# A change to a kernel

A Trainium2 kernel in Tile. Each change is traced through the code before it is run; then its result is given, and at the end why.

## The inputs

From the reference program:

~~~python
D_MODEL = 1024
BATCH = 1
SEQ = 512
DEPTH = 1
CHUNK = 64
S5_WIDTH = 512
S5_GROUP = 16
S5_GROUPS = S5_WIDTH // S5_GROUP
S5_STATE = 64
DT_MIN = 1e-3
DT_MAX = 1e-1
MLA_HEADS = 8
QK_NOPE = 64
QK_ROPE = 32
V_HEAD = 64
Q_LORA = 384
KV_LORA = 256
ROPE_THETA = 10000.0
Q_BLOCK = 128
SGU_WIDTH = 512
SGU_GROUPS = 4
SGU_CHUNK = 128
N_BRANCH = 3
BRANCH_WIDTH = 512
FF_HIDDEN = -(-8 * D_MODEL // (3 * 256)) * 256
DEEPNORM_ALPHA = (2 * DEPTH) ** 0.25
DEEPNORM_BETA = (8 * DEPTH) ** -0.25
LN_EPS = 1e-5
RMS_EPS = 1e-6
NEG_INF = -1e30
IN_WIDTHS = (S5_WIDTH, Q_LORA, KV_LORA, QK_ROPE, SGU_WIDTH, SGU_WIDTH, N_BRANCH * D_MODEL)
IN_OFFSETS = tuple(int(o) for o in np.cumsum(IN_WIDTHS)[:-1])
IN_WIDTH = sum(IN_WIDTHS)
_first_inputs = first_inputs
_narrow_inputs = first_inputs
DEPTH_2 = 2
N_MIXERS = 2
N_ATTN_LAYERS = (DEPTH_2 + 1) // 2
N_MLSTM_LAYERS = DEPTH_2 // 2
DIL_CONFIGS = ((128, 1), (512, 4), (2048, 16))
N_GROUPS = len(DIL_CONFIGS)
ATTN_HEADS = 8
def setup_inputs(seed=0):
    out = dict(first_inputs(seed))
    for name, value in second_inputs(seed + 1).items():
        if name != "x":
            out[name + "_2"] = value
    return out
def setup_inputs(seed=0):
    import zlib
    import numpy as np
    out = dict(_drawn_inputs(seed))
    spreads = {}
    factors = {'s5_b_glu': 8.0,
     'attn_norm_2': 8.0,
     'attn_w_in_2': 8.0,
     'attn_w_out_2': 8.0,
     'mlstm_norm_2': 64.0,
     'mlstm_w_in_2': 64.0,
     'mlstm_conv_w_2': 200.0,
     'mlstm_conv_b_2': 200.0,
     'mlstm_ig_bias_2': 200.0,
     'mlstm_fg_bias_2': 200.0,
     'mlstm_head_gain_2': 200.0,
     'mlstm_w_out_2': 64.0,
     'ffn_norm_2': 8.0,
     'ffn_w_in_2': 8.0,
     'ffn_w_out_2': 8.0}
    for name, (base, spread) in spreads.items():
        noise = np.random.default_rng([zlib.crc32(name.encode()), seed]).standard_normal(out[name].shape)
        drawn = base * np.exp(spread * noise) if base else spread * noise
        out[name] = jnp.asarray(drawn.astype(out[name].dtype))
    for name, factor in factors.items():
        out[name] = (out[name] * factor).astype(out[name].dtype)
    return out
~~~

## The kernel

This version passes the check below. Parts that the changes do not touch are left out, as marked.

~~~python
import math
import numpy as np
import concourse.bass as bass
import concourse.tile as tile
from concourse import mybir
from concourse.masks import make_identity
F32 = mybir.dt.float32
F32R = mybir.dt.float32r
I32 = mybir.dt.int32
AF = mybir.ActivationFunctionType
ALU = mybir.AluOpType
AX = mybir.AxisListType
P = 128
T = 512
# ... lines 15 to 18 left out
NEG = -1e30
ALPHA = 2.0 ** 0.25
MAGIC = 12582912.0
# ... lines 22 to 33 left out
class Bg:
    def __init__(self, gen, rate=1.0, delay=0.0):
        self.gen = gen
        self.delay = delay
        self.every = 1.0 / rate
        self.at = None
        self.done = False
    def one(self):
        if not self.done:
            try:
                return next(self.gen)
            except StopIteration:
                self.done = True
    def steps(self, now):
        if self.at is None:
            self.at = now + self.delay
        n = 0
        while not self.done and self.at <= now:
            n += 1
            self.at += self.every
        return n
    def hold(self, now, lag):
        if lag:
            self.at = max(self.at, now + lag)
    def finish(self):
        while not self.done:
            self.one()
class Lin:
    keep = 0
    def __init__(self, w, K, groups, kind, kt, k0=0, rot=0):
# ... lines 64 to 69 left out
        self.k0 = k0
# ... lines 71 to 73 left out
        for gi, ents in enumerate(self.groups):
# ... lines 75 to 89 left out
    def __init__(self, tiles, interleaved=False):
        self.tiles = tiles
# ... lines 92 to 125 left out
    def tile(self, t, evac):
        ready = self.clock + self.LAT
        def add(fn, deps, *engines):
            x = Task(t, fn, deps, *engines)
            self.todo.append(x)
            return x
        first = Task(t, None, ())
        first.end = ready
        self.make(t, evac, first, add)
        self.left[t] = sum(x.tile == t for x in self.todo)
        self.evacs += [x for x in self.todo if x.deps[0] is first]
# ... lines 137 to 171 left out
        while any(x.end is None for x in self.evacs):
# ... lines 173 to 180 left out
class Core:
    NPG = 36
# ... lines 183 to 203 left out
    def page(self, shape=None, dt=F32, name="pg"):
        return self.pg.tile(list(shape or [P, 1024]), dt, tag="pg", name=self.nm(name))
    def split_page(self, name="hl", w=512):
        return self.page([P, 2, w], F32R, name)
    def xtile(self, name="xT"):
        return self.xp.tile([P, 4, 2, T], F32R, tag="xT", name=self.nm(name))
    def t2(self, w=512, dt=F32, name="t2"):
        return self.tp.tile([P, 520], dt, tag="t2", name=self.nm(name))[:, :w]
    def small(self, shape, dt=F32, name="s", tag=None, bufs=None):
        return self.sm.tile(list(shape), dt, tag=tag or name, name=self.nm(name), bufs=bufs)
    def ps(self, name="ps"):
        return self.pp.tile([P, 512], F32, tag="ps", name=self.nm(name), bufs=8)
    def split(self, hi, lo, src, hi_eng="act", lo_eng="dve", half=False, later=None):
        nc = self.nc
        if half:
            nc.scalar.activation(hi, src, AF.Copy, scale=0.5)
            nc.vector.scalar_tensor_tensor(lo, src, 0.5, hi.bitcast(F32), op0=ALU.mult, op1=ALU.subtract)
            return
        if hi_eng == "act":
            nc.scalar.copy(hi, src)
        elif hi_eng == "dve":
            nc.vector.tensor_copy(hi, src)
        else:
            nc.gpsimd.tensor_copy(hi, src)
        eng = nc.vector if lo_eng == "dve" else nc.gpsimd
        f = lambda: eng.tensor_tensor(lo, src, hi.bitcast(F32), op=ALU.subtract)
        if later is None:
            f()
        else:
            later.append(f)
    def mm3(self, out, a, b, start, stop):
        nc = self.nc
        nc.tensor.matmul(out, a[0], b[0], start=start, stop=False)
        nc.tensor.matmul(out, a[0], b[1], start=False, stop=False)
        nc.tensor.matmul(out, a[1], b[0], start=False, stop=stop)
# ... lines 239 to 347 left out
        for gi in range(first, len(lin.groups)):
# ... lines 349 to 364 left out
        for gi, ents in enumerate(lin.groups):
# ... lines 366 to 467 left out
        it = self.small([P, n], I32, "rq_i", tag=f"rq_i{n}", bufs=2)[:p]
        y = self.small([P, n], F32, "rq_y", tag=f"rq_y{n}", bufs=8)[:p]
        t = self.small([P, n], F32, "rq_t", tag=f"rq_t{n}", bufs=2)[:p]
        self.nc.vector.tensor_scalar(it, ms.bitcast(I32), 1, None, op0=ALU.logical_shift_right)
# ... lines 472 to 485 left out
        for _ in range(3):
# ... lines 487 to 496 left out
        cs = [1.0]
        for _ in range(3):
# ... lines 499 to 529 left out
    def fm_tasks(self, add, src, t, xts, deps, order="same"):
# ... lines 531 to 545 left out
        nc.scalar.activation(junk, src, AF.Square, accum_out=ss)
# ... lines 547 to 586 left out
    def bcast_row(self, row, width, name="bc", page=None):
        pg = page if page is not None else self.page(name=name)
        self.nc.sync.dma_start(pg[:, :width], row.unsqueeze(0).to_broadcast([P, width]))
        return pg
    def dump(self, name, ap):
        if self.dbg and name in self.dbg:
            self.nc.sync.dma_start(self.dbg[name], ap)
    def fm_pe(self, src, nk=KD):
        res = []
        for k0 in range(0, nk, 4):
# ... lines 597 to 601 left out
    def fm_split(self, pss, tiles, t, order="same", hi_eng="act", later=None):
        for ps, x in zip(pss, tiles):
# ... lines 604 to 616 left out
        self.ident = self.cp.tile([P, P], F32, name="ident")
# ... lines 618 to 624 left out
        self.magic = self.cp.tile([P, 1], F32, name="magic")
        nc.gpsimd.memset(self.magic, MAGIC)
    def run(self):
        tc = self.tc
        with tc.tile_pool(name="cp", bufs=1) as self.cp, tc.tile_pool(
            name="sm", bufs=2
        ) as self.sm, tc.tile_pool(name="tp", bufs=self.NT2) as self.tp, tc.tile_pool(
            name="pp", bufs=1, space=bass.MemoryType.PSUM
        ) as self.pp, tc.tile_pool(name="dr", bufs=1, space=bass.MemoryType.DRAM) as self.dr, tc.tile_pool(
            name="xp", bufs=2
        ) as self.xp, tc.tile_pool(name="pg", bufs=self.NPG) as self.pg:
# ... lines 636 to 694 left out
    def resid(self, lin, xT, h, gain, first, post=None, stats=None, tail=2):
        nc = self.nc
        late = lambda gi: post and (lin.keep or gi == len(lin.groups) - 1)
        def ev(gi, t, ps):
            cs = slice(gi * 512, gi * 512 + 512)
# ... lines 700 to 742 left out
    def rms_norm(self, h, g, then):
# ... lines 744 to 750 left out
        def tasks(t, evac, first, add):
            box = {}
            def norm(c):
                if c == 0:
                    box["x"] = self.page(name="xn")
                cs = slice(c * 512, c * 512 + 512)
# ... lines 757 to 768 left out
class Block1(Core):
    ROT = [(p + 16) % 32 for p in range(32)]
    def ada_cond(self):
# ... lines 772 to 774 left out
        cs = self.small([8, P], name="csil", bufs=1)
        nc.scalar.activation(cs, craw, AF.Silu)
        ps = self.ps("ct")
# ... lines 778 to 780 left out
    def first_input(self):
        nc = self.nc
        self.ada_cond()
        H = D // 2
# ... lines 785 to 796 left out
        xp = [self.page([P, 2, 512], name="xf") for _ in range(4)]
        xf = [xp[k // 2][:, k % 2, :] for k in range(KD)]
        ws = {}
        for half in range(2):
            hs = slice(half * H, half * H + H)
# ... lines 802 to 838 left out
        def modulate(half, src, beside):
            xt = xts[half]
            for k in range(4):
                sh, sc = (cols[half][:, 2 * k + j : 2 * k + j + 1] for j in range(2))
# ... lines 843 to 855 left out
        src = [turn(k) for k in range(4)]
# ... lines 857 to 873 left out
    def ada_gen(self, j, plus_one, dst, ahead=2, dma=None, eng=None):
# ... lines 875 to 898 left out
        pss = []
# ... lines 900 to 913 left out
    def ada_rows(self, parts, fused):
# ... lines 915 to 925 left out
        for i, (j, plus, row) in enumerate(parts):
# ... lines 927 to 940 left out
            pss = [self.ps("adac") for _ in range(2)]
# ... lines 942 to 954 left out
        for i, src in enumerate((sc, sh, self.ins["ln1_g"], self.ins["ln1_b"])):
# ... lines 956 to 965 left out
    def vec_cols(self):
        nc = self.nc
        rows = self.small([40, P], name="vrows", bufs=1)
        b = self.ins["b_in"][0]
        at = 0
        for src in (b[0:512], b[1184:1696], b[2208:5280], self.ins["s5_d"][0], self.ins["s5_b_glu"][0]):
            m = src.shape[0] // P
            nc.gpsimd.dma_start(rows[at : at + m, :], src.rearrange("(m p) -> m p", p=P))
            at += m
        yield
        ps = self.ps("vc")
        nc.tensor.transpose(ps[:, :40], rows, self.ident[:40, :40])
        self.vc = self.cp.tile([P, 40], F32, name="vcols")
        nc.vector.tensor_copy(self.vc, ps[:, :40])
        for sl in (slice(8, 32), slice(36, 40)):
            nc.vector.tensor_scalar(self.vc[:, sl], self.vc[:, sl], 0.5, None, op0=ALU.mult)
    def s5_params(self):
# ... lines 983 to 991 left out
        ld = self.small([16, 2], name="s5ld", bufs=1)
        nc.sync.dma_start(ld, ins["s5_log_dt"][0].rearrange("(i g) -> i g", g=2))
        bp = self.page([P, 4, 256], name="s5b")
        br, bi, t0, t1 = (bp[:, i, :].rearrange("p (i c) -> p i c", i=16) for i in range(4))
# ... lines 996 to 1020 stand in the diff
        def g3(ap):
            return ap.rearrange("i (g s) -> i g s", g=2)
        def tt(a, b, op):
            o = new()
            nc.vector.tensor_tensor(o, a, b, op=op)
            return o
# ... lines 1027 to 1029 left out
        mag = new()
        nc.scalar.activation(mag, x, AF.Exp)
# ... lines 1032 to 1038 left out
        sn, cn = new(), new()
        self.sincos(r, 0, 16, P, sn, cn)
        l2 = tt(lr, lr, ALU.mult)
        i2 = tt(li, li, ALU.mult)
# ... lines 1043 to 1048 stand in the diff
        aim = tt(mag, sn, ALU.mult)
        am1 = new()
        nc.vector.tensor_scalar(am1, are, 1.0, None, op0=ALU.subtract)
        a = tt(am1, lr, ALU.mult)
        b = tt(aim, li, ALU.mult)
        nc.vector.tensor_tensor(a, a, b, op=ALU.add)
        nc.vector.tensor_tensor(a, a, rden, op=ALU.mult)
        fre = a
        nc.vector.tensor_tensor(b, aim, lr, op=ALU.mult)
        nc.vector.tensor_tensor(am1, am1, li, op=ALU.mult)
        nc.vector.tensor_tensor(b, b, am1, op=ALU.subtract)
        nc.vector.tensor_tensor(b, b, rden, op=ALU.mult)
        fim = b
# ... lines 1062 to 1066 left out
        nc.vector.tensor_copy(uh, u)
        fh = new()
        nc.vector.tensor_copy(fh, uh.bitcast(F32))
        for part in pi_parts(TWO_PI, (12, 24)):
# ... lines 1071 to 1083 stand in the diff
        nc.vector.tensor_tensor(t0, fr, br, op=ALU.mult)
        nc.vector.tensor_tensor(t1, fi, bi, op=ALU.mult)
        nc.vector.tensor_tensor(t0, t0, t1, op=ALU.subtract)
# ... lines 1087 to 1252 stand in the diff
        nc.sync.dma_start(wr, self.ins["sgu_w_s"][0].rearrange("g i j -> i g j"))
        nc.gpsimd.memset(wr[0:64, :, 64:128], 0.0)
        yield
        ps = self.ps("sgut")
        for g in range(4):
            nc.tensor.transpose(ps[:, g * P : g * P + P], wr[:, g, :], self.ident)
        self.sguT = self.page(name="sguT")[:, :512]
        yield
        nc.scalar.copy(self.sguT, ps)
        yield
    def mla_tab(self):
        self.tab1 = yield from self.rope_tables(self.iota_t[64:96], 64, self.ins["freq1"], "tab1")
        yield
    def sgu_gen(self, sv, su):
        nc = self.nc
        gb = self.page(name="sgb")
        nc.sync.dma_start(gb[:, 0:512], self.ins["sgu_ln_g"][0].unsqueeze(0).to_broadcast([P, 512]))
        nc.sync.dma_start(gb[:, 512:1024], self.ins["sgu_ln_b"][0].unsqueeze(0).to_broadcast([P, 512]))
        sgub = self.page([P, 512], name="sgub")
        nc.sync.dma_start(
            sgub, self.ins["sgu_b_s"][0].rearrange("g i -> (g i)").unsqueeze(0).to_broadcast([P, 512])
# ... lines 1274 to 1307 left out
    def rope_tables(self, pos, p0, freqs, cname, copies=1):
# ... lines 1309 to 1320 left out
        tab = self.page([P, 2, T], name=cname)
# ... lines 1322 to 1324 left out
    def rope_fm(self, dst, src, tab, p0, pool=True):
        nc = self.nc
        sl = slice(p0, p0 + 32)
        sh = self.t2(name="rsh")
# ... lines 1329 to 1355 left out
        for lst, base, nk in ((cqT, 0, 3), (ckvT, 672, 2)):
            for k in range(nk):
                ps = self.ps("cT")
# ... lines 1359 to 1367 left out
        ps = self.ps("kpeT")
# ... lines 1369 to 1375 left out
    def mla_gen(self, prep, res):
# ... lines 1377 to 1431 left out
        scale = f32(96 ** -0.5)
        qts, qps, ups, ss_, sm_, pr_, pt_, pts_, ops_ = {}, {}, {}, {}, {}, {}, {}, {}, {}
        kts = lambda h: kps[h // 2 % 2][:96, h % 2, :]
        def up_pe(h):
# ... lines 1436 to 1438 left out
            for k in range(3):
                cs = slice(192 * k + 96 * e, 192 * k + 96 * e + 96)
                self.mm3(q[:96], (hi[:, cs], lo[:, cs]), (cqT[k][:, 0, :], cqT[k][:, 1, :]), k == 0, k == 2)
            kp = None
            if e == 0:
                kp = self.ps("mk")
                for k in range(2):
                    cs = slice(576 + 128 * k, 704 + 128 * k)
# ... lines 1447 to 1561 left out
        for i, pg in enumerate(res):
            self.dump(f"ymlah{i}", pg[:, 0, :].bitcast(F32))
            self.dump(f"ymlal{i}", pg[:, 1, :].bitcast(F32))
    def block1(self):
# ... lines 1566 to 1569 left out
        self.iota_t = self.cp.tile([P, T], F32, name="iota_t")
        nc.gpsimd.iota(self.iota_t, pattern=[[1, T]], base=0, channel_multiplier=0, allow_small_or_imprecise_dtypes=True)
# ... lines 1572 to 1575 left out
        def ev_sv(gi, t, ps):
            nc.vector.tensor_tensor(sv[t], ps, bsv[:, :512], op=ALU.add)
            nc.scalar.activation(sv[t], sv[t], AF.Gelu_apprx_tanh)
        def s5_tables():
            yield from self.s5p
            yield from self.s5_start()
        sp = Bg(s5_tables(), self.SP_RATE, self.SP_AT)
        sw = Bg(self.sgu_weights(), self.SW_RATE, self.SW_AT)
        rt = Bg(self.mla_tab(), 0.5, self.RT_AT)
        adr = [self.dr.tile([1, D], F32, name=f"adarow{i}") for i in range(3)]
# ... lines 1586 to 1588 left out
        self.bgs += [sp, sw, rt, Bg(ada_ln(), self.ADA_RATE, self.ADA_AT)]
        self.bgs.append(Bg(self.ada_rows([(2, 1.0, adr[0])], True), self.ADA_RATE, self.ADA_AT2))
# ... lines 1591 to 1593 left out
        def ev_su(gi, ps):
            for mi in range(2):
                m = 2 * gi + mi
                nc.scalar.activation(su[m], ps[mi], AF.Gelu_apprx_tanh, bias=self.vc[:, 4 + m : 5 + m])
        self.linear_fm(L["sgu"], hT, ev_su)
        self.flush()
        self.drain(sw)
        sg = Bg(self.sgu_gen(sv, su), self.SGU_RATE)
        self.bgs.append(sg)
# ... lines 1603 to 1616 stand in the diff
        css = self.small([P, 8], name="css", bufs=1)
        def ev_cq(gi, t, ps):
            nc.vector.tensor_tensor(cqs[t][:, 0:384], ps[:, :384], bcq[:, 0:384], op=ALU.add)
            j = self.t2(name="junk")
            nc.scalar.activation(j[:, :384], cqs[t][:, 0:384], AF.Square, accum_out=css[:, t : t + 1])
        def ev_ckv(gi, t, ps):
# ... lines 1623 to 1630 left out
        mp = Bg(self.mla_prep(cqs, css, prep), 0.5)
        self.bgs.append(mp)
        del cqs
        gd = self.dr.tile([24, P, T], F32, name="gates")
        def ev_g(gi, ps):
            for mi in range(2):
                m = 2 * gi + mi
                s = self.t2(name="gt")
                nc.scalar.activation(s, ps[mi], AF.Tanh, bias=self.vc[:, 8 + m : 9 + m], scale=0.5)
# ... lines 1640 to 1643 left out
        del hT
        ymla = []
        ml = Bg(self.mla_gen(prep, ymla), self.MLA_RATE)
# ... lines 1647 to 1651 left out
        def branch(b, y, first, last):
# ... lines 1653 to 1659 left out
            def ev(gi, ps):
                for mi in range(2):
                    m = 2 * gi + mi
                    g = gl.pop(m)
                    if first:
                        nc.vector.scalar_tensor_tensor(macc[m], g, 1.0, ps[mi], op0=ALU.add, op1=ALU.mult)
                    else:
                        nc.vector.scalar_tensor_tensor(g, g, 1.0, ps[mi], op0=ALU.add, op1=ALU.mult)
                        nc.vector.tensor_tensor(macc[m], macc[m], g, op=ALU.add)
                    if last:
                        pg = self.split_page("mT")
                        d, s = "p (r l) -> p r l", "p (l r) -> p r l"
                        self.split(
# ... lines 1673 to 1675 left out
                        self.dump(f"merged{m}", macc[m])
                        mT.append(pg)
                load(2 * gi + 2)
                load(2 * gi + 3)
            self.linear_fm(L[f"br{b}"], y, ev)
# ... lines 1681 to 1683 left out
        for q in range(4):
            self.split(yt[:, q, 0, :], yt[:, q, 1, :], su[q])
        branch(2, XT([yt]), True, False)
        del yt, su, sgp
# ... lines 1688 to 1695 stand in the diff
                m = 2 * gi + mi
                s = self.t2(name="glu")
                nc.scalar.activation(s, ps[mi], AF.Tanh, bias=self.vc[:, 36 + m : 37 + m], scale=0.5)
                nc.vector.scalar_tensor_tensor(s, s, 1.0, uf[m], op0=ALU.add, op1=ALU.mult)
                pg = self.split_page("ys5")
                self.split(pg[:, 0, :], pg[:, 1, :], s, half=True)
                self.dump(f"ys5{m}", s)
                ys5.append(pg)
        self.linear_fm(L["glu"], XT([zt]), ev_glu)
# ... lines 1705 to 1711 stand in the diff
        g1, gg, bb = (self.bcast_row(adr[i][0], D, "adav") for i in range(3))
        lnr = [self.bcast_row(ins[row][0], D, row) for row in ("ln1_g", "ln1_b")]
        xr = []
        for r in range(NT):
# ... lines 1716 to 1725 left out
        del mT
        self.grain = 4
        self.bgs += [Bg(self.ln_rest(xr, lnr), 1.0, 5.0), Bg(self.ada_gen(5, True, g2), 0.3, 12.0)]
        self.bgs.append(Bg(self.attn_consts(), 0.2, 50.0))
# ... lines 1730 to 1733 left out
        for t in range(NT):
            self.dump(f"x2_{t}", xr[t][:, :D])
        return xr, XT(nxt)
    def ln_tasks(self, add, evac, first, xr, bst, t):
# ... lines 1738 to 1746 left out
        def bias(_):
# ... lines 1748 to 1761 left out
    def gain_tasks(self, add, dst, xr, t, gg, bb, deps):
        res = []
        for c in range(2):
            cs = slice(c * 512, c * 512 + 512)
# ... lines 1766 to 1799 left out
    def ln_rms_post(self, xr, lg, lb, gain_row):
# ... lines 1801 to 1807 left out
        def tasks(t, evac, first, add):
# ... lines 1809 to 1813 left out
            def square(c):
                cs = slice(c * 512, c * 512 + 512)
                nc.scalar.activation(xn()[:, cs], xr[t][:, cs], AF.Square, scale=D**-0.5, accum_out=ss[:, t, c : c + 1])
            def norm(c):
                cs = slice(c * 512, c * 512 + 512)
                nc.vector.scalar_tensor_tensor(
                    xn()[:, cs], xr[t][:, cs], r(), g[:, cs], op0=ALU.mult, op1=ALU.mult
# ... lines 1821 to 1828 left out
class Block2(Block1):
    S5_RATE = 0.8
    SP_RATE = 1.5
    SP_AT = 6.0
    SW_AT = 10.0
    SW_RATE = 0.5
    S5_AT = 0.0
    RT_AT = 50.0
# ... lines 1837 to 1843 stand in the diff
    CONV_RATE = 0.8
    NORM_LAG = 1
    FIN0 = 14
    FIN1 = 23
# ... lines 1848 to 1858 left out
    def attn_consts(self):
# ... lines 1860 to 1863 left out
        nc.gpsimd.iota(
            tc.rearrange("p (r j) -> p r j", r=4), pattern=[[1, 4], [4, 32]], base=0, channel_multiplier=0,
            allow_small_or_imprecise_dtypes=True,
        )
        nc.gpsimd.tensor_tensor(d, tc, self.ident, op=ALU.mult)
        tp = self.small([P, 1], name="taup", bufs=1)
        nc.vector.tensor_reduce(tp, d, axis=AX.X, op=ALU.add)
        nc.vector.tensor_scalar(d, tc, tp, None, op0=ALU.subtract)
# ... lines 1872 to 1884 left out
        nc.gpsimd.affine_select(
            ov, ov, pattern=[[0, 32], [1, 4]], compare_op=ALU.is_equal, fill=0.0, base=0, channel_multiplier=-1
        )
        m1, m2 = self.am12[:, 0:P], self.am12[:, P : 2 * P]
        nc.gpsimd.memset(m1, 0.0)
        nc.gpsimd.affine_select(
            m1, m1, pattern=[[-1, P]], compare_op=ALU.is_ge, fill=NEG, base=0, channel_multiplier=1
# ... lines 1892 to 1896 left out
        ps = self.ps("oh")
# ... lines 1898 to 1900 left out
        nc.vector.tensor_tensor(m2, m2, m1, op=ALU.min)
        yield
        yield
        pf = self.t2(name="posf")
# ... lines 1905 to 1909 left out
    def dil_attn(self, h, xT):
# ... lines 1911 to 1913 left out
        scale = f32(P ** -0.5)
        oT = {}
        def qk_gen(hd, g, ps, S):
# ... lines 1917 to 1923 left out
            sh = self.t2(name="qks")
# ... lines 1925 to 1948 left out
            for half in range(2 if g == 0 else 1):
                ss = self.ps("as")
                for r in (2 * half, 2 * half + 1) if g == 0 else range(NT):
                    rs = slice(r * P, r * P + P)
                    if g == 0:
                        ks = slice(max(r - 1, 0) * P, r * P + P)
# ... lines 1955 to 1975 left out
        def soft_gen(hd, S):
# ... lines 1977 to 2015 left out
            pv = ps[:, :64].rearrange("p (r s z b) -> p r s z b", r=4, s=2, z=2)
# ... lines 2017 to 2025 left out
            fl = lambda ap: ap.rearrange("p z b -> p (z b)")
# ... lines 2027 to 2045 left out
            for b in range(4):
# ... lines 2047 to 2060 left out
                else:
                    if b == 2:
                        pf = self.page([P, 2, 512], name="aptf")
# ... lines 2064 to 2082 left out
            for b in range(4):
                n = 256 if b < 3 else P
                cs = slice(b % 2 * 256, b % 2 * 256 + n)
# ... lines 2086 to 2108 left out
        core = self
# ... lines 2110 to 2146 left out
        rows = self.t2(name="vrows")
# ... lines 2148 to 2159 left out
        pc = self.ps("mvc")
# ... lines 2161 to 2178 left out
        ig, lf, b, A, M, wi, wsr, em, d0, tm = (rp[i // 2][:, i % 2, :] for i in range(10))
# ... lines 2180 to 2186 left out
        nc.scalar.activation(tm, tm, AF.Exp, scale=-1.0)
# ... lines 2188 to 2195 left out
        nc.vector.tensor_tensor(A, ig, b, op=ALU.subtract)
        nc.vector.memset(tm, 0.0)
        nc.vector.tensor_copy(c3(tm)[:, 1:8, 0:1], c3(b)[:, 0:7, 63:64])
        nc.vector.tensor_tensor_scan(M, tm, A, 0.0, op0=ALU.add, op1=ALU.max)
        ch = self.small([8, 3, 8], name="mch", bufs=1)
        mp, ml, cs = ch[:, 0, :], ch[:, 1, :], ch[:, 2, :]
# ... lines 2202 to 2204 left out
        nc.vector.tensor_tensor(cs, mp, ml, op=ALU.subtract)
# ... lines 2206 to 2208 left out
        nc.vector.tensor_tensor(c3(wi), mp.unsqueeze(2).to_broadcast([8, 8, 64]), c3(M), op=ALU.subtract)
        nc.scalar.activation(wi, wi, AF.Exp)
        nc.vector.tensor_tensor(c3(wsr), c3(A), ml.unsqueeze(2).to_broadcast([8, 8, 64]), op=ALU.subtract)
        nc.scalar.activation(wsr, wsr, AF.Exp)
        nc.vector.tensor_tensor(em, b, M, op=ALU.add)
# ... lines 2214 to 2256 left out
        cp = [self.page([P, 2, 4, 130], name="Cst") for _ in range(2)]
# ... lines 2258 to 2480 left out
        def rows():
            while self.left:
                yield
                yield
            yield from self.mlstm_rows(xT, gb, wgh, wgl, R)
            ready.add("rows")
# ... lines 2487 to 2542 left out
        ogp.extend(self.page([P, 2, 512], name="og") for _ in range(4))
# ... lines 2544 to 2551 left out
        core = self
# ... lines 2553 to 2571 left out
        def dump(n, h):
            for t in range(NT):
                self.dump(f"{n}_{t}", h[t][:, :D])
# ... lines 2575 to 2583 left out
        st, post, _ = self.final(h)
# ... lines 2585 to 2627 left out
~~~

## The check

Each version is built for the chip and then run in the instruction-level simulator with its race detector on. The run must end, and the outputs must be finite and agree with the reference within bounds. A version can fail by a data race, a semaphore race, a deadlock, NaN or inf, wrong values, a read of memory that it has not written, or a refusal by the build. The simulator fills memory that was never written with NaN and refuses most reads of bytes that still belong to an earlier tile. Tile gives a tile its slot at its first write; tiles of one tag take their slots in the order in which the code first writes them, while other ready work may be reordered; a deadlock over slots is found when the kernel is built.

## Change 1, to the kernel above

~~~diff
--- before.py
+++ after.py
@@ -996,25 +996,14 @@
         for g in range(2):
             for src, dst in ((ins["s5_b_re"], br), (ins["s5_b_im"], bi)):
                 nc.sync.dma_start(dst[g * 64 : g * 64 + 64], src[0].rearrange("(i g) s c -> g s i c", g=2)[g])
-        xp = self.page([P, 2, 512], name="s5x")
-        nc.gpsimd.memset(xp.rearrange("p a b -> p (a b)"), 0.0)
         yp = self.page([P, 2, 512], name="s5y")
         yv = yp.rearrange("p a (q g s) -> p a q g s", q=4, g=2)
         for c, src in enumerate((ins["s5_c_re"], ins["s5_c_im"])):
             sv = src[0].rearrange("(q g) c p -> (g c) q p", g=8)
             for g in range(2):
                 nc.sync.dma_start(yv[:, c, :, g, :], sv)
-        par = self.small([P, 2], I32, name="s5par", bufs=1)
-        nc.gpsimd.iota(par, pattern=[[0, 2]], base=0, channel_multiplier=1)
-        yield
-        yield
-        nc.vector.tensor_scalar(par, par, 4, 1, op0=ALU.logical_shift_right, op1=ALU.bitwise_and)
-        pf = self.small([P, 2], name="s5pf", bufs=1)
-        nc.vector.tensor_copy(pf, par)
-        nc.vector.tensor_scalar(pf[:, 0:1], pf[:, 0:1], -1.0, 1.0, op0=ALU.mult, op1=ALU.add)
-        for c in range(2):
-            for g in range(2):
-                nc.vector.tensor_scalar(yv[:, c, :, g, :], yv[:, c, :, g, :], pf[:, g : g + 1], None, op0=ALU.mult)
+        yield
+        yield
         dt = self.small([16, 2], name="s5dt", bufs=1)
         nc.scalar.activation(dt, ld, AF.Exp)
         dtb = dt.unsqueeze(2).to_broadcast([16, 2, 64])
@@ -1043,6 +1032,9 @@
         den = tt(l2, i2, ALU.add)
         rden = new()
         nc.vector.reciprocal(rden, den)
+        m8 = tt(mag, mag, ALU.mult)
+        for _ in range(2):
+            nc.vector.tensor_tensor(m8, m8, m8, op=ALU.mult)
         yield
         yield
         are = tt(mag, cn, ALU.mult)
@@ -1071,13 +1063,17 @@
             nc.vector.scalar_tensor_tensor(rk, fh, -part, rk, op0=ALU.mult, op1=ALU.add)
         fl = new()
         nc.vector.tensor_scalar(fl, rk, f32(1.0 / TWO_PI), None, op0=ALU.mult)
-        yield 2
+        yield 1
         ps = self.ps("s5t")
-        for i, src in enumerate((mag, fh, fl, fre, fim)):
+        for i, src in enumerate((m8, fh, fl, fre, fim, are, aim)):
             nc.tensor.transpose(ps[:, i * 16 : i * 16 + 16], src, self.ident[:16, :16])
-        yield
-        sc = self.cp.tile([P, 80], F32, name="s5cols")
-        nc.vector.tensor_copy(sc, ps[:, :80])
+        pc = [self.ps("s5ct") for _ in range(2)]
+        for c in range(2):
+            for q in range(4):
+                nc.tensor.transpose(pc[c][:, q * P : q * P + P], yp[:, c, q * P : q * P + P], self.ident)
+        yield
+        sc = self.cp.tile([P, 112], F32, name="s5cols")
+        nc.vector.tensor_copy(sc, ps[:, :112])
         self.s5c = sc
         fr = sc[:, 48:64].unsqueeze(2).to_broadcast([P, 16, 16])
         fi = sc[:, 64:80].unsqueeze(2).to_broadcast([P, 16, 16])
@@ -1087,166 +1083,239 @@
         nc.vector.tensor_tensor(t1, fr, bi, op=ALU.mult)
         nc.vector.tensor_tensor(bi, fi, br, op=ALU.mult)
         nc.vector.tensor_tensor(t1, t1, bi, op=ALU.add)
-        self.bT = []
-        for c, src in enumerate((t0, t1)):
-            xv = xp[:, c, :].rearrange("p (i g c) -> p i g c", i=16, g=2)
+        sp = self.page(name="s5cc")
+        cc = sp[:, :512].rearrange("p (a i c) -> p a i c", a=2, i=16)
+        self.s5cc = cc
+        for c in range(2):
+            pv = pc[c].rearrange("p (i g c) -> p i g c", i=16, g=2)
             for g in range(2):
-                nc.gpsimd.tensor_copy(xv[g * 64 : g * 64 + 64, :, g, :], src[g * 64 : g * 64 + 64])
-        yield 3
-        for c in range(2):
-            ps = self.ps("s5bt")
-            for q in range(4):
-                nc.tensor.transpose(ps[:, q * P : q * P + P], xp[:, c, q * P : q * P + P], self.ident)
-            yield
-            pg = self.split_page("bT")
-            self.split(pg[:, 0, :], pg[:, 1, :], ps)
-            self.bT.append(pg)
-            yield
-        self.cT = self.page([P, 2, 512], name="cT")
-        for c in range(2):
-            ps = self.ps("s5ct")
-            for q in range(4):
-                nc.tensor.transpose(ps[:, q * P : q * P + P], yp[:, c, q * P : q * P + P], self.ident)
-            yield
-            nc.scalar.activation(self.cT[:, c, :], ps, AF.Copy, scale=1.0 if c == 0 else -1.0)
-            yield
-    def s5_table(self, i, piece):
-        nc = self.nc
-        fh = self.s5c[:, 16 + i : 17 + i]
-        fl = self.s5c[:, 32 + i : 33 + i]
-        it = self.iota_t
+                hs = slice(64 * g, 64 * g + 64)
+                nc.scalar.activation(cc[hs, c], pv[hs, :, g, :], AF.Copy, scale=1.0 if c == 0 else -1.0)
+        del yp, yv
+        yield
+        yield
+        pw = sp[:, 512:800].rearrange("p (a i k) -> p a i k", a=2, i=16)
+        self.s5pw = pw
+        nc.gpsimd.memset(pw[:, 0, :, 0:1], 1.0)
+        nc.gpsimd.memset(pw[:, 1, :, 0:1], 0.0)
+        nc.vector.tensor_copy(pw[:, :, :, 1:2], sc[:, 80:112].rearrange("p (a i o) -> p a i o", a=2, o=1))
+        q0 = self.t2(128, name="s5q").rearrange("p (a i k) -> p a i k", a=2, i=16)
+        q1 = self.t2(128, name="s5q").rearrange("p (a i k) -> p a i k", a=2, i=16)
+        for m in (1, 2, 4):
+            x0, x1 = q0[:, :, :, :m], q1[:, :, :, :m]
+            sh = [P, 2, 16, m]
+            nc.vector.tensor_tensor(x0, pw[:, :, :, 1 : 1 + m], pw[:, 0:1, :, m : m + 1].to_broadcast(sh), op=ALU.mult)
+            nc.vector.tensor_tensor(x1, pw[:, :, :, 1 : 1 + m], pw[:, 1:2, :, m : m + 1].to_broadcast(sh), op=ALU.mult)
+            nc.vector.tensor_tensor(pw[:, 0, :, m + 1 : 2 * m + 1], x0[:, 0], x1[:, 1], op=ALU.subtract)
+            nc.vector.tensor_tensor(pw[:, 1, :, m + 1 : 2 * m + 1], x0[:, 1], x1[:, 0], op=ALU.add)
+        yield
+        yield
+        self.s5W = [[], []]
+        self.s5kd = self.dr.tile([P, 512], F32, name="s5kd")
+        for h in range(2):
+            w = self.s5_powers(h, 0, t0, t1, False)
+            yield
+            for c in range(2):
+                pss = [self.ps("s5wt") for _ in range(2)]
+                for i in range(8):
+                    nc.tensor.transpose(
+                        pss[i // 4][:, i % 4 * P : i % 4 * P + P], w[c][:, i].rearrange("p k c -> p (k c)"), self.ident
+                    )
+                if c == 0:
+                    ps = self.ps("s5k")
+                    pk = ps[:, :256].rearrange("p (q c g) -> p q c g", q=2, g=8)
+                    for i in range(8):
+                        for g in range(2):
+                            hs = slice(64 * g, 64 * g + 64)
+                            for e in range(2):
+                                nc.tensor.matmul(
+                                    pk[:, i // 4, :, i % 4 * 2 + g], w[e][hs, i].rearrange("p k c -> p (k c)"),
+                                    cc[hs, e, 8 * h + i, :], start=e == 0, stop=e == 1,
+                                )
+                yield
+                if c == 0:
+                    kk = self.t2(256, name="s5k")
+                    nc.scalar.copy(kk, ps[:, :256])
+                    nc.sync.dma_start(self.s5kd[:, 256 * h : 256 * h + 256], kk)
+                pg = self.page([P, 8, P], name="s5W")
+                for j in range(2):
+                    nc.scalar.copy(pg[:, 4 * j : 4 * j + 4].rearrange("p i s -> p (i s)"), pss[j])
+                self.s5W[c].append(pg)
+                yield
+            del w
+    def s5_powers(self, h, k0, re, im, out):
+        nc = self.nc
+        isl = slice(8 * h, 8 * h + 8)
+        sh = [P, 8, 8, 16]
+        ar, ai = (self.s5pw[:, c, isl, k0 : k0 + 8].unsqueeze(3).to_broadcast(sh) for c in range(2))
+        br, bi = (x[:, isl, :].unsqueeze(2).to_broadcast(sh) for x in (re, im))
+        w0, w1, t = (self.page([P, 8, 8, 16], name="s5w") for _ in range(3))
+        nc.vector.tensor_tensor(w0, ar, br, op=ALU.mult)
+        nc.vector.tensor_tensor(t, ai, bi, op=ALU.mult)
+        nc.vector.tensor_tensor(w0, w0, t, op=ALU.add if out else ALU.subtract)
+        nc.vector.tensor_tensor(w1, ar, bi, op=ALU.mult)
+        nc.vector.tensor_tensor(t, ai, br, op=ALU.mult)
+        nc.vector.tensor_tensor(w1, w1, t, op=ALU.subtract if out else ALU.add)
+        return w0, w1
+    def s5_start(self):
+        nc = self.nc
+        it = self.iota_t.rearrange("p (n s) -> p s n", s=8)[:, 0, :].unsqueeze(1).to_broadcast([P, 8, 64])
         s = 6.283185
-        if piece == 0:
-            self.s5_ab[i] = (self.t2(name="ta"), self.t2(name="tb"))
-        a, b = self.s5_ab[i]
-        if piece == 0:
-            nc.scalar.activation(a, it, AF.Identity, scale=fh, bias=self.magic)
-            nc.scalar.activation(b, it, AF.Copy, scale=fh)
-        elif piece == 1:
+        self.s5_tab = []
+        yield
+        yield
+        for h in range(2):
+            fh, fl = (
+                self.s5c[:, k + 8 * h : k + 8 * h + 8].unsqueeze(2).to_broadcast([P, 8, 64]) for k in (16, 32)
+            )
+            a, b = (self.t2(name=n).rearrange("p (i n) -> p i n", i=8) for n in ("ta", "tb"))
+            tab = self.page([P, 2, 512], name="s5tab")
+            nc.vector.tensor_tensor(b, fh, it, op=ALU.mult)
+            nc.scalar.activation(a, b, AF.Identity, bias=self.magic)
             nc.vector.scalar_tensor_tensor(a, a, MAGIC, b, op0=ALU.subtract, op1=ALU.subtract)
-            nc.vector.scalar_tensor_tensor(b, it, fl, a, op0=ALU.mult, op1=ALU.subtract)
+            nc.vector.tensor_tensor(b, fl, it, op=ALU.mult)
+            nc.vector.tensor_tensor(b, b, a, op=ALU.subtract)
+            yield
+            yield
             nc.scalar.activation(a, b, AF.Identity, bias=self.magic)
-        elif piece == 2:
-            tab = self.page([P, 2, 512], name="s5tab")
-            nc.vector.scalar_tensor_tensor(tab[:, 1, :], a, MAGIC, b, op0=ALU.subtract, op1=ALU.subtract)
-            self.s5_tab[i] = tab
-        else:
-            tab = self.s5_tab[i]
+            tv = tab.rearrange("p a (i n) -> p a i n", i=8)
+            nc.vector.scalar_tensor_tensor(tv[:, 1], a, MAGIC, b, op0=ALU.subtract, op1=ALU.subtract)
             nc.scalar.activation(tab[:, 0, :], tab[:, 1, :], AF.Abs)
             nc.scalar.activation(tab[:, 1, :], tab[:, 1, :], AF.Sin, scale=-s)
             nc.scalar.activation(tab[:, 0, :], tab[:, 0, :], AF.Sin, scale=-s, bias=self.halfpi)
-            del self.s5_ab[i]
-    def s5_start(self):
-        self.s5_tab, self.s5_ab = {}, {}
-        yield
-        yield
-        for piece in range(4):
-            for i in range(2):
-                self.s5_table(i, piece)
-                yield
-                yield
-    def s5_main(self, uf):
-        nc = self.nc
-        us, A, B, psy = {}, {}, {}, {}
-        def split_u(q):
-            us[q] = self.split_page("us")
-            self.split(us[q][:, 0, :], us[q][:, 1, :], uf[q])
-        def rows(i):
-            return A[i][:, 0, :], A[i][:, 1, :], B[i][:, 0, :], B[i][:, 1, :]
-        def y_pe(i):
-            if i < 0:
-                return
-            q, j = divmod(i, 4)
-            if j == 0:
-                psy[q] = self.ps("psy")
-            cs = slice(q * P + 32 * j, q * P + 32 * j + 32)
-            os = psy[q][32 * j : 32 * j + 32, :]
-            nc.tensor.matmul(os, self.cT[:, 0, cs], A[i][:, 0, :], start=True, stop=False)
-            nc.tensor.matmul(os, self.cT[:, 1, cs], A[i][:, 1, :], start=False, stop=True)
-            del A[i]
-        def y_el(i):
-            if i >= 0 and i % 4 == 3:
-                q = i // 4
-                nc.vector.scalar_tensor_tensor(
-                    uf[q], uf[q], self.vc[:, 32 + q : 33 + q], psy.pop(q), op0=ALU.mult, op1=ALU.add
+            self.s5_tab.append(tab)
+            yield
+            yield
+    def s5_main(self, uf, ud, yd, yf):
+        nc = self.nc
+        U, V, M, G, A, B, Y = [], {}, {}, {}, {}, {}, {}
+        tabs, cc, W = self.s5_tab, self.s5cc, self.s5W
+        del self.s5_tab, self.s5cc, self.s5W
+        def g_pe(h):
+            G[h] = [self.ps("s5g") for _ in range(2)]
+            for c in range(2):
+                for i in range(8):
+                    for g in range(2):
+                        hs = slice(64 * g, 64 * g + 64)
+                        nc.tensor.matmul(
+                            G[h][c][hs, 64 * i : 64 * i + 64], W[c][h][:, i, hs], U[h][:, 2 * i + g, :],
+                            start=True, stop=True,
+                        )
+        def turn_in(h):
+            A[h] = self.page([P, 2, 512], name="s5A")
+            B[h] = self.page([P, 2, 512], name="s5B")
+            cos, sin = tabs[h][:, 0, :], tabs[h][:, 1, :]
+            gr, gi = G.pop(h)
+            nc.vector.tensor_tensor(A[h][:, 0], gr, cos, op=ALU.mult)
+            nc.vector.tensor_tensor(B[h][:, 0], gi, sin, op=ALU.mult)
+            nc.vector.tensor_tensor(A[h][:, 1], gi, cos, op=ALU.mult)
+            nc.vector.tensor_tensor(B[h][:, 1], gr, sin, op=ALU.mult)
+            nc.vector.tensor_tensor(A[h][:, 0], A[h][:, 0], B[h][:, 0], op=ALU.add)
+            nc.vector.tensor_tensor(A[h][:, 1], A[h][:, 1], B[h][:, 1], op=ALU.subtract)
+        def scan(h):
+            d = self.t2(name="s5dec")
+            dv = d.rearrange("p (i n) -> p i n", i=8)
+            nc.scalar.copy(dv, self.s5c[:, 8 * h : 8 * h + 8].unsqueeze(2).to_broadcast([P, 8, 64]))
+            nc.gpsimd.memset(dv[:, :, 0:1], 0.0)
+            for c in range(2):
+                nc.vector.tensor_tensor_scan(B[h][:, c], d, A[h][:, c], 0.0, op0=ALU.mult, op1=ALU.add)
+        def turn_out(h):
+            cos, sin = (tabs[h][:, c, :].unsqueeze(1).to_broadcast([P, 2, 512]) for c in range(2))
+            nc.vector.tensor_tensor(A[h], B[h], cos, op=ALU.mult)
+            nc.vector.tensor_tensor(B[h], B[h], sin, op=ALU.mult)
+            nc.vector.tensor_tensor(A[h][:, 0], A[h][:, 0], B[h][:, 1], op=ALU.subtract)
+            nc.vector.tensor_tensor(A[h][:, 1], A[h][:, 1], B[h][:, 0], op=ALU.add)
+            del B[h]
+        def responses(h):
+            for q in (2 * h, 2 * h + 1):
+                M[q] = self.page([P, P, 8], name="s5m")
+                nc.gpsimd.memset(M[q], 0.0)
+                for t in range(8):
+                    nc.sync.dma_start(
+                        M[q][16 * (7 - t) :, 16 * t : 16 * t + 16, :],
+                        self.s5kd[: 16 * t + 16, P * q : P * q + P].rearrange("p (c g) -> p c g", g=8),
+                    )
+        def y_pe(q):
+            Y[q] = self.ps("psy")
+            h = q // 2
+            m = M.pop(q)
+            for j in range(8):
+                i, g = q % 2 * 4 + j // 2, j % 2
+                hs = slice(64 * g, 64 * g + 64)
+                nc.tensor.matmul(
+                    Y[q][:, 64 * j : 64 * j + 64], m[:, :, j], U[h][:, 2 * i + g, :], start=True, stop=False,
                 )
-                self.dump(f"s5y{q}", uf[q])
-        yield
-        split_u(0)
-        yield
-        for s in range(18):
-            if self.Y_AT == 0:
-                y_pe(s - 2)
-            if s < 16:
-                q, j = divmod(s, 4)
-                kr = slice(32 * j, 32 * j + 32)
-                bu = []
                 for c in range(2):
-                    ps = self.ps("bu")
-                    b = self.bT[c]
-                    self.mm3(
-                        ps,
-                        (b[kr, 0, q * P : q * P + P], b[kr, 1, q * P : q * P + P]),
-                        (us[q][kr, 0, :], us[q][kr, 1, :]),
-                        True,
-                        True,
+                    nc.tensor.matmul(
+                        Y[q][:, 64 * j + 1 : 64 * j + 64], V[h][c][hs, i].rearrange("p k c -> p (k c)"),
+                        A[h][hs, c, 64 * i : 64 * i + 63], start=False, stop=c == 1,
                     )
-                    bu.append(ps)
-            yield
-            if 2 <= s + 1 < 16:
-                self.s5_table(s + 1, 3)
-            if s < 16:
-                A[s] = self.page([P, 2, 512], name="s5A")
-                B[s] = self.page([P, 2, 512], name="s5B")
-                cos, sin = self.s5_tab[s][:, 0, :], self.s5_tab[s][:, 1, :]
-                m1, m3, m2, m4 = rows(s)
-                nc.vector.tensor_tensor(m1, bu[0], cos, op=ALU.mult)
-                nc.vector.tensor_tensor(m2, bu[1], sin, op=ALU.mult)
-                nc.gpsimd.tensor_tensor(m1, m1, m2, op=ALU.add)
-                nc.vector.tensor_tensor(m3, bu[1], cos, op=ALU.mult)
-                nc.vector.tensor_tensor(m4, bu[0], sin, op=ALU.mult)
-                nc.gpsimd.tensor_tensor(m3, m3, m4, op=ALU.subtract)
-                if s + 2 < 16:
-                    self.s5_table(s + 2, 0)
-            if self.Y_AT == 0:
-                y_el(s - 2)
-            yield
-            if self.Y_AT == 1:
-                y_pe(s - 2)
-            yield
-            if self.Y_AT == 1:
-                y_el(s - 2)
-            i = s - 1
-            if 0 <= i < 16:
-                cos, sin = self.s5_tab[i][:, 0, :], self.s5_tab[i][:, 1, :]
-                m1, m3, m2, m4 = rows(i)
-                nc.vector.tensor_tensor(m1, m2, cos, op=ALU.mult)
-                nc.vector.tensor_tensor(m3, m4, cos, op=ALU.mult)
-                nc.gpsimd.tensor_tensor(m4, m4, sin, op=ALU.mult)
-                nc.gpsimd.tensor_tensor(m2, m2, sin, op=ALU.mult)
-            if s + 2 < 16:
-                self.s5_table(s + 2, 1)
-            if s % 4 == 2 and s < 12:
-                split_u(s // 4 + 1)
-            yield
-            if self.Y_AT == 2:
-                y_pe(s - 2)
-            yield
-            if self.Y_AT == 2:
-                y_el(s - 2)
-            if s < 16:
-                mag = self.s5c[:, s : s + 1].to_broadcast([P, T])
-                m1, m3, m2, m4 = rows(s)
-                nc.vector.tensor_tensor_scan(m2, mag, m1, 0.0, op0=ALU.mult, op1=ALU.add)
-                nc.vector.tensor_tensor_scan(m4, mag, m3, 0.0, op0=ALU.mult, op1=ALU.add)
-            if 0 <= i < 16:
-                m1, m3, m2, m4 = rows(i)
-                nc.vector.tensor_tensor(m1, m1, m4, op=ALU.subtract)
-                nc.gpsimd.tensor_tensor(m3, m3, m2, op=ALU.add)
-                del B[i], self.s5_tab[i]
-            if s + 2 < 16:
-                self.s5_table(s + 2, 2)
-            yield
+        def y_el(h):
+            ys = self.page([P, 16, 64], name="s5ys")
+            for q in range(2):
+                nc.scalar.copy(ys[:, 8 * q : 8 * q + 8].rearrange("p g n -> p (g n)"), Y.pop(2 * h + q))
+            for t in range(8):
+                nc.sync.dma_start(
+                    yd[256 * h : 256 * h + 256, 64 * t : 64 * t + 64].rearrange("(g c) n -> c g n", c=16),
+                    ys[16 * t : 16 * t + 16],
+                )
+            yf.append(self.page([P, 2, 512], name="s5yf"))
+        def y_in(h):
+            nc.sync.dma_start(yf[h], yd[256 * h : 256 * h + 256].rearrange("(q p) f -> p q f", q=2))
+        yield
+        for h in range(2):
+            U.append(self.page([P, 16, 64], name="s5u"))
+            for s in range(8):
+                nc.sync.dma_start(
+                    U[h][16 * (7 - s) : 16 * (8 - s)],
+                    ud[256 * h : 256 * h + 256, 64 * s : 64 * s + 64].rearrange("(g c) n -> c g n", c=16),
+                )
+        yield 2
+        g_pe(0)
+        yield
+        turn_in(0)
+        scan(0)
+        yield
+        g_pe(1)
+        yield
+        del W
+        turn_in(1)
+        scan(1)
+        yield
+        yield
+        responses(0)
+        turn_out(0)
+        V[0] = self.s5_powers(0, 1, cc[:, 0], cc[:, 1], True)
+        yield
+        yield
+        turn_out(1)
+        yield
+        for q in range(2):
+            y_pe(q)
+        yield
+        del V[0], A[0]
+        y_el(0)
+        responses(1)
+        V[1] = self.s5_powers(1, 1, cc[:, 0], cc[:, 1], True)
+        yield 1
+        for q in range(2, 4):
+            y_pe(q)
+        yield
+        del V[1], A[1], U, cc
+        y_in(0)
+        y_el(1)
+        yield 3
+        yield
+        y_in(1)
+        for q in range(2):
+            y = yf[0][:, q, :]
+            nc.vector.scalar_tensor_tensor(uf[q], uf[q], self.vc[:, 32 + q : 33 + q], y, op0=ALU.mult, op1=ALU.add)
+        yield 2
+        yield
+        for q in range(2, 4):
+            y = yf[1][:, q - 2, :]
+            nc.vector.scalar_tensor_tensor(uf[q], uf[q], self.vc[:, 32 + q : 33 + q], y, op0=ALU.mult, op1=ALU.add)
+        yield
     def sgu_weights(self):
         nc = self.nc
         wr = self.page([P, 4, P], name="sguw")
@@ -1603,14 +1672,21 @@
         del sv, svp
         up = [self.page([P, 2, 512], name="u") for _ in range(2)]
         uf = [up[m // 2][:, m % 2, :] for m in range(4)]
+        ud = self.dr.tile([512, 512], F32, name="s5ud")
+        yd = self.dr.tile([512, 512], F32, name="s5yd")
         def ev_u(gi, ps):
             for mi in range(2):
                 m = 2 * gi + mi
-                nc.scalar.activation(uf[m], ps[mi], AF.Identity, bias=self.vc[:, m : m + 1])
+                nc.scalar.activation(
+                    uf[m].rearrange("p (s n) -> p s n", s=8), ps[mi].rearrange("p (n s) -> p s n", s=8),
+                    AF.Identity, bias=self.vc[:, m : m + 1],
+                )
+            nc.scalar.dma_start(ud[256 * gi : 256 * gi + 256].rearrange("(q p) f -> p q f", q=2), up[gi])
         self.linear_fm(L["u5"], hT, ev_u)
         self.flush()
         self.drain(sp)
-        s5 = Bg(self.s5_main(uf), self.S5_RATE, self.S5_AT)
+        yf = []
+        s5 = Bg(self.s5_main(uf, ud, yd, yf), self.S5_RATE, self.S5_AT)
         self.bgs.append(s5)
         bcq = self.bcast_row(b_in[512:1184], 672, "bcq")
         cqs = [self.page(name="cq") for _ in range(NT)]
@@ -1688,8 +1764,13 @@
         self.drain(s5)
         zt = self.xtile("zT")
         for q in range(4):
-            nc.scalar.activation(uf[q], uf[q], AF.Gelu_apprx_tanh)
-            self.split(zt[:, q, 0, :], zt[:, q, 1, :], uf[q])
+            z = yf[q // 2][:, q % 2, :]
+            nc.scalar.activation(
+                z.rearrange("p (n s) -> p s n", s=8), uf[q].rearrange("p (s n) -> p s n", s=8), AF.Gelu_apprx_tanh
+            )
+            uf[q] = z
+            self.split(zt[:, q, 0, :], zt[:, q, 1, :], z)
+        del up
         ys5 = []
         def ev_glu(gi, ps):
             for mi in range(2):
@@ -1705,7 +1786,7 @@
         self.flush()
         del zt
         branch(0, ys5, False, False)
-        del ys5, up, uf
+        del ys5, uf, yf
         self.drain(ml)
         branch(1, ymla, False, True)
         del ymla
@@ -1837,7 +1918,6 @@
     ADA_AT = 7.0
     ADA_AT2 = 18.0
     SGU_RATE = 0.7
-    Y_AT = 2
     ADA_RATE = 1.0
     ROWS_RATE = 0.8
     ROWS_AT = 2.0
~~~

### Trace

1. The hunks in order.
- 996: drops page `xp`, `par`, `pf` and the parity mask on `yv`.
- 1043: adds `m8` = mag^8 through `tt`.
- 1071: seven transposes into `ps`; two more PSUM tiles `pc` take the transposes of `yp`; `sc` grows to 112 columns.
- 1087: replaces `bT`, `cT` and `s5_table` with page `sp` (`cc`, `pw`), `s5_powers`, the pages `s5W`, DRAM `s5kd`, the PSUM tile `s5k`, two tables, and a chunked `s5_main` (`U`, `G`, `A`, `B`, `M`, `V`, `Y`, `ys`, `yf`).
- 1603: DRAM `ud`, `yd`; `ev_u` permutes time and stores `up[gi]`.
- 1688: Gelu writes into `yf` and undoes the permutation.
- 1705, 1837: `del` list changed, `Y_AT` dropped.

2. `new()` is called once more for `m8`, and `are`, `aim` now live until the transposes. The definition of `new` is left out, so its capacity cannot be checked.

3. Is the mask still needed? `yv[:, c, :, g, :]` holds partition (g8, c) for both copies g. After the transpose, `pc[c]` has partition (g, s) and column q·128 + g8·16 + c. As `(i g c)`, q·8 + g8 = 2i + g', which is the group number. The copy takes `pv[hs, :, g, :]`, so half g gets group 2i+g, and the mask is redundant. Both halves of `cc` are written, in and out on the same partitions.

4. `pw` spans 288 = 2·16·9 columns. k=0 comes from the memsets, k=1 from `sc[:, 80:112]` (`are`, `aim`, transposes 5 and 6). m=1 writes k=2, m=2 writes 3..4, m=4 reads 1..4 and writes 5..8. Real part x0[0] − x1[1], imaginary x0[1] + x1[0]: a correct complex product, and every read follows its write.

5. The response matmuls:
`pk[:, i // 4, :, i % 4 * 2 + g], w[e][hs, i]..., cc[hs, e, 8 * h + i, :], start=e == 0, stop=e == 1`.
With `hs = slice(64 * g, 64 * g + 64)`, both operands start at partition 0 for g=0 and at 64 for g=1, K=64, M=128, N=16. The value is wr·cr + wi·(−ci) = Re(a^k B C), as wanted. The written-bits hold: each pair e=0, e=1 is adjacent, `start` clears the bank's bits, and finished columns keep their data.

6. Does anything order those writes against each other? Trips for h=0, c=0: i=0, g=0 writes columns 0, 8, …, 120 of `ps` from rows 0-63 of the array. i=0, g=1 writes columns 1, 9, …, 121 of the same tile from rows 64-127. i=7, g=1 writes columns 135, …, 255. All 32 matmuls go to the single tile `ps = self.ps("s5k")`, [128, 512] fp32, one bank, on all four quadrants. The Trainium skill, "TensorE: Matmul & The Clock Gate", states that the row tile position follows the operands' start partition and that matmuls on distinct row groups run concurrently. So g=0 is row tile 0 and g=1 is row tile 64.

7. The Trainium skill, "PSUM — Partial Sum Buffer", states that different row tiles may not access one bank at the same time, that software must synchronise them, and that such writes into one bank and quadrant raise the collision error or give wrong sums. Matmuls finish in program order, but that does not stop them overlapping. Tile gives two TensorE instructions queue order only. The columns of g=0 and g=1 are disjoint, but both lie in the one bank, and the loop has no second tile. The matmul (i=0, g=0, e=1) and its neighbour (i=0, g=1, e=0) are an unordered pair of row-tile writes in one bank. This is a PSUM bank conflict, and it recurs at every switch of g.

8. The removed code had K=32 row tiles through `kr`, but each pair went to a fresh `self.ps("bu")`, one row tile per bank. The change gives up that separation.

9. `y_pe` has the same pattern. For j=0: a K=128 matmul into `Y[q][:, 0:64]`, then two K=64 matmuls from rows 0-63 into columns 1..63. For j=1: a K=128 matmul into 64:128, then rows 64-127 into 65..127. A full-array matmul stands between the two halves and shares rows with each. Whether it counts as a separate row tile from them, the Trainium skill does not say. This is a possible second site, met later than step 7.

10. `g_pe`: `W[c][h][:, i, hs]` is K=128, M=64, the output starts at partition 64g, and these are column tiles on disjoint quadrants. Each is a lone `start=True, stop=True` matmul, so it is legal and clean. W's partition is (k, c) and U's block 7−s holds step s, so weight a^(7−s) meets u at time 8n+s.

11. Tables. `it` = `iota_t` viewed `(n s)` at s=0 gives 0, 8, …, 504, the chunk phase. `a`, `b` are 512 wide, `tv[:, 1]` matches [P, 8, 64]. `scan` uses `m8` from `s5c[:, 8h:8h+8]` with column 0 of each i zeroed, which resets the state between the eight groups. After `turn_out`, A holds the state at the end of chunk n, and `y_pe` feeds `64*i : 64*i+63` into columns shifted by one.

12. `V` with `out=True`, re = cr, im = −ci: w0 = ar·cr + ai·(−ci), w1 = ar·(−ci) − ai·cr, with k0=1 giving a^(t+1) up to k=8. y = w0·xr + w1·xi = Re(C a^(t+1) x). `cc[:, 0]` is [P, 16, 16], sliced by `isl`, consistent.

13. `responses`: t=0 copies `s5kd[:16]` to partitions 112..127; t=7 copies all 128 to 0..127. Block b gets lag k = b − 7 + t = t − s, which is causal, and the memset covers the rest. `s5kd` columns 256h + 128(i//4) + 8c + (i%4·2+g) match `P*q` and `j`. Both halves are written in `s5_params`, drained before `s5_main`.

14. DRAM round trips. `ud` rows 256·gi.. are written in `ev_u` before `s5_main` is traced. `yd` gets all eight t blocks in `y_el(h)` before `y_in(h)`, in the order y_el(0), y_in(0), y_el(1), y_in(1). Column 64t+n matches `uf`'s `(s n)` layout, and the Gelu writes `(n s)` back into `yf`, after its last read.

15. Slots. `s5_params` holds `ps` and two `pc`, later two `pss` and `s5k`: three of 8 banks beside the linear layers, whose use is left out. Page demand peaks near W 4, tables 2, U 2, A/B 4, `sp` 1, then M 2 and V 3, out of 36. The other holders are left out, so a slot deadlock can be neither shown nor excluded.

16. Weighing. The arithmetic, shapes and first writes close. A refusal or slot deadlock at build is possible but rests on unseen lines. The alternating row tiles into the one `s5k` bank in step 7 are present on every schedule and come before `y_pe`. The forecast is a PSUM bank conflict reported as a data race in `s5_params`.

Verdict before the run: it fails with a data race (chance of passing: 30 in 100).

### Result

The version failed with a data race.

~~~text
PsumBankConflict: PSUM bank conflict (core 0): PE WRITE(s5k_122_688) and the earlier PE WRITE(s5k_122_688) both use PSUM bank 1, partitions 0-31, and nothing orders them: the earlier instruction is PE instruction #235 and engine PE is only synchronized with PE instructions through #185. PSUM collision: two Tensor Engine matmuls from different row tiles (stationary operands at SBUF partitions 0 and 64, tiling mode 64x128) write the same PSUM bank quadrant (partitions 0-127 and 0-127) without ordering. The PE array runs different row tiles of one tiling mode concurrently; on trn2 this is NRT error 1004 (PSUM_COLLISION) at 4 or more fp32 columns per matmul and silently wrong sums at 1-2 columns.
Prior Instruction I-690 :  PE Matmult wait:S[DVE_49]>=107 out=[dt.float32@s5k_122_688_set:[[512, 128], [8, 16]]] in=[dt.float32@s5cc_105_597_set+256:[[1024, 64], [1, 16]], dt.float32@s5w_118_670_set:[[1024, 64], [1, 128]]] start_tensor_calc=False stop_tensor_calc=True tile_size=(64, 128) tile_position=(0, 0) 
Current Instruction I-691 :  PE Matmult out=[dt.float32@s5k_122_688_set+1:[[512, 128], [8, 16]]] in=[dt.float32@s5cc_105_597_set+65536:[[1024, 64], [1, 16]], dt.float32@s5w_117_669_set+65536:[[1024, 64], [1, 128]]] start_tensor_calc=True stop_tensor_calc=False tile_size=(64, 128) tile_position=(64, 0) 
~~~

## Trying a fix

Step 7 found this fault: I-690 (row 0, `e=1`) and I-691 (row 64, offset +1) are its named pair in bank 1, instance `s5k_122_688`. Each `g` needs its own bank; `y_pe`, step 9, mixes the same row tiles in `Y[q]` and is regrouped too.

~~~diff
--- before.py
+++ after.py
@@ -1122,20 +1122,23 @@
                         pss[i // 4][:, i % 4 * P : i % 4 * P + P], w[c][:, i].rearrange("p k c -> p (k c)"), self.ident
                     )
-                if c == 0:
-                    ps = self.ps("s5k")
-                    pk = ps[:, :256].rearrange("p (q c g) -> p q c g", q=2, g=8)
-                    for i in range(8):
-                        for g in range(2):
-                            hs = slice(64 * g, 64 * g + 64)
-                            for e in range(2):
-                                nc.tensor.matmul(
-                                    pk[:, i // 4, :, i % 4 * 2 + g], w[e][hs, i].rearrange("p k c -> p (k c)"),
-                                    cc[hs, e, 8 * h + i, :], start=e == 0, stop=e == 1,
-                                )
+                ps = self.ps("s5k")
+                pk = ps[:, :256].rearrange("p (q c g) -> p q c g", q=2, g=8)
+                hs = slice(64 * c, 64 * c + 64)
+                for i in range(8):
+                    for e in range(2):
+                        nc.tensor.matmul(
+                            pk[:, i // 4, :, i % 4 * 2 + c], w[e][hs, i].rearrange("p k c -> p (k c)"),
+                            cc[hs, e, 8 * h + i, :], start=e == 0, stop=e == 1,
+                        )
                 yield
                 if c == 0:
                     kk = self.t2(256, name="s5k")
-                    nc.scalar.copy(kk, ps[:, :256])
+                nc.scalar.copy(
+                    kk.rearrange("p (n z) -> p n z", z=2)[:, :, c],
+                    ps[:, :256].rearrange("p (n z) -> p n z", z=2)[:, :, c],
+                )
+                if c == 1:
                     nc.sync.dma_start(self.s5kd[:, 256 * h : 256 * h + 256], kk)
+                    del kk
                 pg = self.page([P, 8, P], name="s5W")
                 for j in range(2):
@@ -1236,23 +1239,25 @@
                         self.s5kd[: 16 * t + 16, P * q : P * q + P].rearrange("p (c g) -> p c g", g=8),
                     )
-        def y_pe(q):
-            Y[q] = self.ps("psy")
-            h = q // 2
-            m = M.pop(q)
-            for j in range(8):
-                i, g = q % 2 * 4 + j // 2, j % 2
+        def y_pe(h):
+            for g in range(2):
+                Y[g] = self.ps("psy")
                 hs = slice(64 * g, 64 * g + 64)
-                nc.tensor.matmul(
-                    Y[q][:, 64 * j : 64 * j + 64], m[:, :, j], U[h][:, 2 * i + g, :], start=True, stop=False,
-                )
-                for c in range(2):
+                for i in range(8):
+                    m = M[2 * h + i // 4]
                     nc.tensor.matmul(
-                        Y[q][:, 64 * j + 1 : 64 * j + 64], V[h][c][hs, i].rearrange("p k c -> p (k c)"),
-                        A[h][hs, c, 64 * i : 64 * i + 63], start=False, stop=c == 1,
+                        Y[g][:, 64 * i : 64 * i + 64], m[:, :, i % 4 * 2 + g], U[h][:, 2 * i + g, :],
+                        start=True, stop=False,
                     )
+                    for c in range(2):
+                        nc.tensor.matmul(
+                            Y[g][:, 64 * i + 1 : 64 * i + 64], V[h][c][hs, i].rearrange("p k c -> p (k c)"),
+                            A[h][hs, c, 64 * i : 64 * i + 63], start=False, stop=c == 1,
+                        )
+            del M[2 * h], M[2 * h + 1]
         def y_el(h):
             ys = self.page([P, 16, 64], name="s5ys")
-            for q in range(2):
-                nc.scalar.copy(ys[:, 8 * q : 8 * q + 8].rearrange("p g n -> p (g n)"), Y.pop(2 * h + q))
+            yv = ys.rearrange("p (i g) n -> p g i n", g=2)
+            for g in range(2):
+                nc.scalar.copy(yv[:, g], Y.pop(g).rearrange("p (i n) -> p i n", i=8))
             for t in range(8):
                 nc.sync.dma_start(
@@ -1291,6 +1296,5 @@
         turn_out(1)
         yield
-        for q in range(2):
-            y_pe(q)
+        y_pe(0)
         yield
         del V[0], A[0]
@@ -1299,6 +1303,5 @@
         V[1] = self.s5_powers(1, 1, cc[:, 0], cc[:, 1], True)
         yield 1
-        for q in range(2, 4):
-            y_pe(q)
+        y_pe(1)
         yield
         del V[1], A[1], U, cc
~~~

Each `s5k` and `psy` tile now takes 64-row matmuls from one half only. The PSUM count stays three and two tiles; columns still map to group 2i+g. New risk: `kk` keeps one `t2` slot across two yields, and the K=128 matmuls still share `psy` with 64-row ones. Slot deadlock, bounds and other faults hidden behind the first conflict remain open, so the chance is moderate. Chance of passing: 66 in 100.

The patched version passed the check.

The run confirms that the patched version builds, is free of reported races and gives values within bounds; it was not run on a chip. This is a cure: each `s5k` and `psy` tile takes its 64-row matmuls from one half, so the two 64-row tiles no longer share a live bank. A bank for each `g` was one way; the fault is the missing order, so a wait between the halves would also have served. The `s5k` peak stays three tiles, but the c=1 round rises from two to three. The response matmuls of the two halves are now issued in different rounds. No run tested the `y_pe` hunk alone.

## Why change 1 failed

The deciding rule comes from the message and from the Trainium skill, "PSUM — Partial Sum Buffer": different row tiles of one tiling mode run concurrently and must not write one bank and quadrant unsynchronised. Error 1004 comes from 4 fp32 columns per matmul; these write 16, so a chip would be harmed too. Before the change, `self.ps("bu")` gave each `mm3` its own tile, hence one row tile per live bank.

The trace in hindsight. Step 7 decided it and named the reported pair; the columns of step 6 recount correctly. Step 8 says "each pair went to a fresh `self.ps("bu")`": each `mm3`, three matmuls, got its own tile, two tiles per trip of `s` below 16. Its conclusion, one row tile per bank, holds.

Steps 2 and 15 rested on left-out lines (`new`, the other slot holders). The failing version built and reached the simulator, which settles the doubts about a refusal or a slot deadlock. Step 9 stays undecided for the failing `y_pe`, which no run reached with its fault isolated; the patched version keeps K=128 and K=64 matmuls in one bank but separates the two K=64 halves.

To carry over. When a change adds matmuls with K below 128 whose operands start at different partitions (here 0 and 64), list which PSUM tile each row tile writes. Two row tiles of one tiling mode writing one bank and quadrant can collide even on disjoint columns, unless a wait or an explicit drain separates them.
